# A change to a kernel

A Trainium2 kernel in raw Bass. Each change is traced through the code before it is run; then its result is given, and at the end why.

## The inputs

From the reference program:

~~~python
D_MODEL = 1024
BATCH = 1
SEQ = 256
DEPTH = 2
CHUNK = 64
N_MIXERS = 2
N_A_LAYERS = (DEPTH + 1) // 2
N_B_LAYERS = DEPTH // 2
N_VRES = max(N_B_LAYERS - 1, 0)
PLE_DIM = 256
D_FF = 2816
RMS_EPS = 1e-6
GMLP_BLOCK = 128
GMLP_WIDTH = 2 * D_MODEL
GMLP_GROUPS = 8
GMLP_GROUP_DIM = GMLP_WIDTH // GMLP_GROUPS
LN_EPS = 1e-5
RWKV_HEAD_DIM = 64
RWKV_HEADS = D_MODEL // RWKV_HEAD_DIM
DECAY_LORA = 64
AAA_LORA = 64
MV_LORA = 32
GATE_LORA = 160
GN_EPS = 64e-5
N_MIXERS_2 = 3
D_HEAD = 64
ROT_DIM = D_HEAD // 4
ROPE_THETA = 500000.0
NEG_INF = -1e30
N_NORMS = 8
A_PAIRS = ((128, 1), (512, 4), (2048, 16))
A_HEADS = 8
A_BLOCK = 64
B_HEADS = 16
B_KV_HEADS = 4
B_RADIUS = 128
B_BLOCK = 128
C_HEADS = 16
GRID_W = 64
NA_ROWS = 8
NA_COLS = 16
NA_QC = 16
NA_KC = 2 * NA_QC
_drawn_inputs = setup_inputs
def setup_inputs(seed=0):
    out = dict(first_inputs(seed))
    for name, value in second_inputs(seed + 1).items():
        if name != "x":
            out[name + "_2"] = value
    return out
def setup_inputs(seed=0):
    import zlib
    import numpy as np
    out = dict(_drawn_inputs(seed))
    spreads = {}
    factors = {'b_a0': 2.72, 'b_k_k': 8.0, 'b_sink_2': 8.0}
    for name, (base, spread) in spreads.items():
        noise = np.random.default_rng([zlib.crc32(name.encode()), seed]).standard_normal(out[name].shape)
        drawn = base * np.exp(spread * noise) if base else spread * noise
        out[name] = __import__('jax').numpy.asarray(drawn.astype(out[name].dtype))
    for name, factor in factors.items():
        out[name] = (out[name] * factor).astype(out[name].dtype)
    return out
~~~

## The kernel

This version passes the check below. Parts that the changes do not touch are left out, as marked.

~~~python
from contextlib import ExitStack
import numpy as np
import concourse.bass as bass
from concourse import mybir
F32 = mybir.dt.float32
F32R = mybir.dt.float32r
BF16 = mybir.dt.bfloat16
ALU = mybir.AluOpType
ACT = mybir.ActivationFunctionType
AX = mybir.AxisListType.X
P = 128
T = 2
S = T * P
# ... lines 14 to 23 left out
HD = 64
# ... lines 25 to 28 left out
N_RAW = 3
N_W = 7
N_FIRST = 6
STAGES = (("ffn", 0, 0, 0), ("gmlp", 0, 0, 0), ("ffn", 0, 0, 1), ("ple", 0, 0, 0),
# ... lines 33 to 64 left out
    same = a[:, None] // HD == a[None, :] // HD
# ... lines 66 to 81 left out
    def up(self, *key, by=1):
        assert key not in self.now, (self.name, key)
        self.value += by
        self.now[key] = self.value
        return self.sem, by
# ... lines 87 to 91 left out
    def wait_ge(self, count, *key):
        if self.final:
            value = count.said[key]
            if self.passed.get(count.name, 0) < value:
                self.passed[count.name] = value
                self.e.wait_ge(count.sem, value)
# ... lines 98 to 100 left out
class Nothing:
    def then_inc(self, *a):
        return self
    def matmul(self, *a, **k):
        return self
    def transpose(self, *a, **k):
        return self
    def activation(self, *a, **k):
        return self
# ... lines 110 to 117 left out
    def copy_predicated(self, *a, **k):
        return self
    def tensor_reduce(self, *a, **k):
        return self
    def tensor_copy(self, *a, **k):
        return self
    def reciprocal(self, *a, **k):
        return self
    def memset(self, *a, **k):
        return self
# ... lines 128 to 132 left out
        self.at, self.size, self.last = at, (k1 - k0) * n, last
class Layer:
    def __init__(self, nk, blocks, chunks, first, kc=4, pc=2, head=1, tail=1):
# ... lines 136 to 149 left out
        end = len(self.parts) - self.tail
        self.groups = [self.parts[:head]] + [[p] for p in self.parts[head:end]]
        if self.tail:
            self.groups.append(self.parts[end:])
        self.order = [(t, p) for group in self.groups for t in range(T) for p in group]
        self.steps = T * sum(p.k1 - p.k0 for p in self.parts)
        self.end = [max(p.j for p in self.parts if p.b == b) for b in range(len(blocks))]
def layers_of(A):
    layers, chunks = {}, []
    def add(n, name, nk, blocks, **k):
        first = sum(len(l.parts) for l in layers.values())
        layers[n, name] = Layer(nk, blocks, chunks, first, **k)
# ... lines 162 to 196 left out
class Net:
    def __init__(self, nc, A, out, ctx, stages):
        self.A, self.out, self.n_stages = A, out, stages
        self.layers, self.chunks = layers_of(A)
        self.parts = [p for l in self.layers.values() for p in l.parts]
        self.last_part = sum(len(l.parts) for (n, _), l in self.layers.items() if n < stages)
        self.all_chunks = sum(1 for c in self.chunks if c[3] < self.last_part)
        def at(name, offset, shape, dt):
            return nc.alloc_sbuf_tensor_at(name, shape, dt, offset=BASE + offset)
# ... lines 206 to 222 left out
        XO = o
# ... lines 224 to 245 left out
        self.PL = at("PL", o + 4096, [P, PD // P, S], F32R)
# ... lines 247 to 277 left out
        self.XL2 = at("rXL", EO + 40960, [P, DK, S], F32R)
        self.TH = at("rTH", AO, [P, 4, S], F32)
        self.RK = [at("rE0", PO + 4096, [P, 512], F32), at("rE1", JO, [P, 512], F32)]
        self.BT = at("rE2", BO + 6144, [P, 512], F32)
        c0 = self.layers[5, "out"].parts[0].chunk
        first, second = (RO + ((c0 + i) % N_RAW) * 8192 for i in (1, 2))
# ... lines 284 to 290 stand in the diff
        self.sL = [at(f"sLL{o}", AO + 2048 * o, [P, 4, 2, HD], F32) for o in range(2)]
        self.sY = [at(f"sYY{o}", PO + 2048 * o, [P, 4, 2, HD], F32) for o in range(2)]
        self.sM = [at(f"sMM{t}", BO + 4096 * t, [P, 8, 2, HD], F32) for t in range(T)]
        self.sA = [at(f"sSA{t}", first + 4096 * t, [P, 8, 2, HD], F32) for t in range(T)]
        self.sS = [at(f"sSS{i}", second + 2048 * i, [P, 8, HD], F32) for i in range(2)]
        self.dQT = at("dQT", EO, [P, 12, S], F32)
# ... lines 297 to 317 left out
        self.banks = [ctx.enter_context(nc.psum_tensor(f"bank{i}", [P, 1024], F32)) for i in range(4)]
# ... lines 319 to 333 left out
        self.used = [count(f"used{t}") for t in range(T)]
# ... lines 335 to 343 left out
        self.product = count("product")
        self.moved = count("moved")
        self.made = count("made")
        self.figured = count("figured")
        self.columns, self.used_columns, self.place = {}, 0, {}
        self.restart()
    def restart(self):
# ... lines 351 to 353 left out
        self.bank_busy = [[] for _ in range(8)]
        self.bc_busy = [[] for _ in range(3)]
# ... lines 356 to 388 left out
    def linear(self, pe, n, name, xh, xl, ready, until, during):
        layer = self.layers[n, name]
        step, pairs = 0, {}
        for t, p in layer.order:
# ... lines 393 to 414 left out
            m.then_inc(*self.used[t].up(p.j))
    def pe_turn_x(self, pe, n, t, b):
        bank = self.turn_bank(pe, ("x", n, t, b), (self.x_scaled, n, t, b))
# ... lines 418 to 428 left out
        bank = self.turn_bank(pe, ("hid", n, b), (self.hid_hi, n, b), (self.hid_lo, n, b))
# ... lines 430 to 450 left out
    def pe_start(self, pe):
        bank = self.turn_bank(pe, "gains", (self.consts, "gains"))
        pe.wait_ge(self.neg, "zero")
        zero = self.CT[1][:, 0, :]
        for i in range(9):
            pe.e.matmul(self.bank(5)[:, 0:P], zero, zero, start=True, stop=True)
# ... lines 457 to 464 left out
        bank = self.turn_bank(pe, "late", (self.consts, "late"))
# ... lines 466 to 470 left out
        bank = self.turn_bank(pe, ("p", n + 1), (self.p_hi, n + 1), (self.p_lo, n + 1))
# ... lines 472 to 479 left out
        def up(step):
            self.pe_turn_own(pe, n, step)
            if n == 0 and step == 30:
                self.pe_late(pe)
            if second and step == 40:
                self.pe_turn_p(pe, n)
            if step == 32:
                self.pe_turn_hidden(pe, n, 0)
            elif step >= 44 and (step - 44) % 16 == 0:
                self.pe_turn_hidden(pe, n, (step - 44) // 16 + 1)
# ... lines 490 to 509 left out
    def round(self, act, j):
# ... lines 511 to 514 left out
        if j >= N_W:
            act.wait_ge(self.used[1], j - N_W)
        for c0, c1, key in self.pieces(j):
            act.e.activation(self.wh[j % N_W][:, c0:c1], self.raw[p.chunk % N_RAW][:, p.at + c0:p.at + c1],
                             ACT.Copy).then_inc(*self.rounded.up(*key))
# ... lines 520 to 524 left out
    def act_x_hi(self, act, n, t, b):
        act.wait_ge(self.x_scaled, n, t, b)
        act.e.activation(self.XH[:, 4 * b:4 * b + 4, t * P:(t + 1) * P], self.CT[b][:, :, :], ACT.Copy).then_inc(
# ... lines 528 to 551 left out
    def act_out(self, act, n):
# ... lines 553 to 555 left out
        for i, p in enumerate(layer.parts):
# ... lines 557 to 559 left out
            if i == half - 1:
                for t in range(T):
                    act.wait_ge(self.used[t], layer.end[0])
# ... lines 563 to 575 left out
    def act_square_out(self, act, n, t, ss):
        layer = self.layers[n, "out"]
        act.wait_ge(self.used[t], layer.end[1])
# ... lines 579 to 583 left out
    def act_start(self, act):
# ... lines 585 to 588 left out
        act.e.activation(self.GT[:, 0, :], self.bank(self.place["turn", "gains"])[:, 0:P], ACT.Copy).then_inc(
# ... lines 590 to 598 left out
    def act_late(self, act):
        bank = self.bank(self.place["turn", "late"])
        act.wait_ge(self.turned, "late")
        act.e.activation(self.GT[:, 1, :], bank[:, 0:P], ACT.Copy).then_inc(*self.consts.up("gains2"))
        act.e.activation(self.MT[:, 0:56], bank[:, P:P + 56], ACT.Copy).then_inc(*self.consts.up("late"))
    def act_hidden(self, act, n, b):
        bank = self.bank(self.place["turn", ("hid", n, b)])
        act.wait_ge(self.turned, "hid", n, b)
        act.e.activation(self.AH[:, 2 * b:2 * b + 2, :], bank.rearrange("p (k s) -> p k s", k=2), ACT.Copy).then_inc(
            *self.hid_hi.up(n, b))
    def act_p(self, act, n):
        bank = self.bank(self.place["turn", ("p", n + 1)])
        act.wait_ge(self.turned, "p", n + 1)
        act.e.activation(self.PH[:, :, :], bank.rearrange("p (k s) -> p k s", k=2), ACT.Copy).then_inc(
            *self.p_hi.up(n + 1))
    def act_ffn(self, act, n):
        layer = self.layers[n, "up"]
        sc = self.cols(2 * T, "sc", n)
        for i, p in enumerate(layer.parts):
# ... lines 618 to 627 left out
            if i % 4 == 3:
                b = i // 4
                for t in range(T):
                    act.wait_ge(self.used[t], layer.end[b])
# ... lines 632 to 637 left out
    def act_ple(self, act, n):
        layer = self.layers[n, "embed"]
        for i, p in enumerate(layer.parts):
# ... lines 641 to 644 left out
            for t in range(T):
                act.wait_ge(self.used[t], layer.end[i])
                act.wait_ge(self.resid, n - 1, t, 1)
                act.e.activation(self.TMP[:, t, i, 0:512], self.pair((n, "embed", i))[t], ACT.Copy).then_inc(
# ... lines 649 to 666 left out
    def act_gate(self, act, n, b, t):
# ... lines 668 to 670 left out
        act.wait_ge(self.used[t], layer.end[b])
# ... lines 672 to 687 left out
    def dve_x_scale(self, dve, n, t, b):
        block, c = self.gains(n)
        bank = self.bank(self.place["turn", ("x", n, t, b)])
        g = self.GT[:, block, c + 4 * b:c + 4 * b + 4].unsqueeze(2).broadcast_to([P, 4, P])
# ... lines 692 to 695 left out
        if STAGES[n][0] == "dilated":
            dve.e.tensor_tensor(self.CT[b][:, :, :].rearrange("p k (c b) -> p k c b", c=4), bank.rearrange(
                "p (k b c) -> p k c b", k=4, c=4),
                self.GT[:, block, c + 4 * b:c + 4 * b + 4].unsqueeze(2).unsqueeze(2).broadcast_to([P, 4, 4, 32]),
# ... lines 700 to 773 left out
    def dve_start(self, dve):
        dve.e.memset(self.CT[1][:, 0, :], 0.0).then_inc(*self.neg.up("zero"))
# ... lines 776 to 786 left out
        bank = self.bank(self.place["turn", ("hid", n, b)])
# ... lines 788 to 792 left out
        bank = self.bank(self.place["turn", ("p", n + 1)])
# ... lines 794 to 900 left out
    def pool_ffn(self, pool, n):
        _, block, layer, i = STAGES[n]
# ... lines 903 to 924 left out
    def load(self, sp, c):
        src, k, n, _ = self.chunks[c]
        to = self.raw[c % N_RAW][:, 0:k * n].rearrange("p (k n) -> p k n", k=k)
# ... lines 928 to 932 left out
        if c < N_RAW:
            to = to.rearrange("p k (s n) -> p k s n", s=2)
            for k0, count in ((0, self.d_early[c]), (2, self.d_raw[c])):
                keys = ((0,), (1,)) if k0 == 0 else (("half", c), (c,))
                for s in range(2):
                    sp.e.dma_start(to[:, k0:k0 + 2, s, :], src[:, k0:k0 + 2, s, :]).then_inc(*count.up(*keys[s], by=16))
            return
        if len(src.shape) == 4:
            to = to.rearrange("p k (s n) -> p k s n", s=2)
            sp.e.dma_start(to[:, :, 0, :], src[:, :, 0, :]).then_inc(*self.d_raw[c % N_RAW].up("half", c, by=16))
            to, src = to[:, :, 1, :], src[:, :, 1, :]
        sp.e.dma_start(to, src).then_inc(*self.d_raw[c % N_RAW].up(c, by=16))
# ... lines 945 to 1012 left out
        bank = self.turn_bank(pe, ("y", q), (self.moved, "y", q), (self.made, "yl", q))
# ... lines 1014 to 1020 left out
    def act_gmlp(self, act, n):
# ... lines 1022 to 1024 left out
        for i, p in enumerate(layer.parts):
            self.act_own(act, n, i)
            if i == 5:
                for q in range(2):
                    act.wait_ge(self.turned, "ws", q)
                    act.e.activation(self.gW[:, 4 * q:4 * q + 4, :], self.bank(self.place["turn", ("ws", q)]).rearrange(
                        "p (g i) -> p g i", g=4), ACT.Copy).then_inc(*self.moved.up("ws", q))
# ... lines 1032 to 1062 left out
    def act_gmlp_turned(self, act, c):
        for q in (2 * c, 2 * c + 1):
            act.wait_ge(self.turned, "y", q)
            act.e.activation(self.gYH[:, 2 * q:2 * q + 2, :], self.bank(self.place["turn", ("y", q)]).rearrange(
                "p (k s) -> p k s", k=2), ACT.Copy).then_inc(*self.moved.up("y", q))
    def dve_gmlp(self, dve, n):
# ... lines 1069 to 1071 left out
        for i, p in enumerate(layer.parts):
# ... lines 1073 to 1081 left out
            if i == 17 or i != 19 and i % 4 == 3:
                b = 4 if i == 17 else i // 4
                bias = self.place["bc", ("bias", b // 2)]
                for t in range(T):
                    dve.wait_ge(self.used[t], layer.end[b])
# ... lines 1087 to 1139 left out
    def pool_gmlp(self, pool, n):
        A = self.A
        pool.wait_ge(self.used[1], self.layers[n - 1, "out"].end[1])
# ... lines 1143 to 1214 left out
        bank = self.turn_bank(pe, "rsp", (self.moved, "rsp"))
# ... lines 1216 to 1222 left out
        banks = [self.take_bank(pe, 2 * pair + u, (self.made, "dmasked", i, u)) for u in range(2)]
# ... lines 1224 to 1236 left out
        banks = [self.turn_bank(pe, ("dpt", i, u), (self.moved, "dpt", i, u)) for u in range(2)]
# ... lines 1238 to 1250 left out
        banks = [self.take_bank(pe, 2 * pair + e, (self.moved, "o", t, e), (self.made, "o", t, e)) for e in range(2)]
# ... lines 1252 to 1275 left out
    def act_dilated(self, act, n):
        layer = self.layers[n, "in"]
        rs = self.cols(T, "rsp", n)
        def take(b):
            for t in range(T):
                to = self.dVD[:, t, b - 6, :] if b >= 6 else self.TMP[:, t, b % 2, 0:512]
                act.wait_ge(self.used[t], layer.end[b])
# ... lines 1283 to 1287 left out
                act.e.activation(to, self.pair((n, "in", b))[t], ACT.Copy, scale=rs[:, t:t + 1]).then_inc(
                    *self.moved.up("qkv", b, t))
        first, last = self.DIL_FIRST, len(layer.parts)
        for i, p in enumerate(layer.parts[:first]):
            self.act_own(act, n, i)
            if i == 1:
                act.e.activation(self.dCP[:, :].rearrange("p (c b) -> p c b", c=4), self.ident[:, :].rearrange(
                    "p (b c) -> p c b", c=4), ACT.Copy).then_inc(*self.moved.up("dcp"))
            if i == 3:
                act.wait_ge(self.product, "rsp")
                act.e.activation(rs, self.bank(self.place["turn", "rsp"])[:, 0:T], ACT.Copy).then_inc(
# ... lines 1299 to 1302 left out
        for k in range(first, last + 1):
# ... lines 1304 to 1312 left out
            if 1 <= i <= 8:
                for u in range(2):
                    act.wait_ge(self.turned, "dpt", i - 1)
                    act.e.activation(self.dPT[i - 1][:, u, :], self.bank(self.place["turn", ("dpt", i - 1, u)]),
                                     ACT.Copy).then_inc(*self.moved.up("dpt", i - 1, u))
        for t in range(T):
            act.wait_ge(self.product, "o", t)
            for e in range(2):
                act.e.activation(self.dil_out(self.XH, t, e), self.dil_sum(t, e), ACT.Copy).then_inc(
# ... lines 1322 to 1333 left out
    def act_dil_out(self, act, n):
        layer = self.layers[n, "out"]
        ss = self.cols(2 * T, "out", n)
        def weight(b, t):
            act.wait_ge(self.used[t], layer.end[b])
# ... lines 1339 to 1418 left out
    def dve_dil_qk(self, dve, b):
        to = self.dQT if b < 3 else self.dKT
# ... lines 1421 to 1425 left out
    def pool_dilated(self, pool, n):
        pool.wait_ge(self.used[1], self.layers[n - 1, "out"].end[1])
# ... lines 1428 to 1496 left out
    def pe_gqa_turn(self, pe, i):
        pp = self.qPS[i % 4]
        for kt in range(2):
            bank = self.turn_bank(pe, ("gpt", i, kt), (self.made, "gpt", i) if kt == 0 else (self.moved, "gpt", i))
            pe.wait_ge(self.figured, "gpr", i)
# ... lines 1502 to 1508 left out
        bank = self.take_bank(pe, k, (self.moved, "go", i), (self.made, "go", i))
# ... lines 1510 to 1516 left out
    def act_gqa(self, act, n):
        layer = self.layers[n, "in"]
        rs = self.cols(T, "rs", n)
        def take(b):
            to = self.qKT if b == 0 else self.qQT
            for p in (0, 2):
                act.wait_ge(self.turned, "gqk", b, p)
                c = p if b == 0 else 4 * (b - 1) + p
                act.e.activation(to[:, c:c + 2, :], self.bank(self.place["turn", ("gqk", b, p)]).rearrange(
                    "p (i s) -> p i s", i=2), ACT.Copy).then_inc(*self.moved.up("qk", b, p))
        for i, p in enumerate(layer.parts):
# ... lines 1528 to 1543 left out
            if i % 4 == 3:
                b = i // 4
                c = (2, 0, 1)[b]
                for t in range(T):
                    act.wait_ge(self.used[t], layer.end[b])
# ... lines 1549 to 1565 left out
    def act_gqa_turned(self, act, i):
# ... lines 1567 to 1569 left out
        act.e.activation(self.qPT[i % 2][:, 1, :, :], self.bank(self.place["turn", ("gpt", i, 1)]).rearrange(
            "p (j n) -> p j n", n=P), ACT.Copy).then_inc(*self.moved.up("gpt", i))
    def act_gqa_out(self, act, i):
        kv, t = i // 2, i % 2
        act.wait_ge(self.product, "go", i)
        act.e.activation(self.XH[:, 2 * kv:2 * kv + 2, t * P:(t + 1) * P], self.bank(
            self.place["go", i])[:, 0:S].rearrange("p (a s) -> p a s", a=2), ACT.Copy).then_inc(*self.moved.up("go", i))
# ... lines 1577 to 1653 left out
    def pool_gqa(self, pool, n):
        pool.wait_ge(self.used[1], self.layers[n - 1, "out"].end[1])
# ... lines 1656 to 1661 left out
        for i in range(8):
# ... lines 1663 to 1666 left out
            m.then_inc(*self.figured.up("gpr", i))
# ... lines 1668 to 1690 left out
        bank = self.turn_bank(pe, ("h", t, q), (self.made, "ht", t, q))
# ... lines 1692 to 1712 left out
    def pe_beside_r(self, pe, step):
        if step == 15:
# ... lines 1715 to 1719 left out
            for k in range(DK):
                for part in (1, 0):
                    m = pe.e.matmul(self.bank(6)[self.HALF[part], 0:S], self.W1[1 + part][:, k, :],
                                    self.LO[1 - (part == 0)][:, k, :], start=(k == 0), stop=(k == DK - 1))
            m.then_inc(*self.product.up("lora", "aw"))
        if step in (18, 22, 26, 30):
# ... lines 1726 to 1729 left out
            for part, which in enumerate("aw"):
                h = self.HALF[part]
# ... lines 1732 to 1761 left out
    def act_normed(self, act, t):
        act.wait_ge(self.rs, "h", t)
        act.e.activation(self.hn[:, t, :], self.H[:, t, :], ACT.Copy, scale=self.cols(T, "hss")[:, t:t + 1]).then_inc(
            *self.moved.up("hn", t))
    def act_mixed(self, act, m, t, q):
        ks, at = self.mixed_at(m, t, q)
        act.wait_ge(self.made, "mixed", m, t, q)
        act.e.activation(self.rwkv_input(m)[0][:, ks, at], self.mixed(m, t, q).rearrange(
            "p (k s) -> p k s", s=at.stop - at.start), ACT.Copy).then_inc(*self.moved.up("xm", m, t, q))
    def act_rwkv_in(self, act, n):
# ... lines 1772 to 1778 left out
        for name, to in (("k", self.K), ("r", self.R), ("v", self.VV)):
            layer = self.layers[n, name]
            for i, p in enumerate(layer.parts):
# ... lines 1782 to 1790 left out
                if i % 4 == 3:
                    for t in range(T):
                        act.wait_ge(self.used[t], layer.end[p.b])
                        act.e.activation(to[:, t, p.b * 512:(p.b + 1) * 512], self.pair((n, name, p.b))[t], ACT.Copy).then_inc(
                            *self.moved.up(name, p.b, t))
    def act_beside_k(self, act, i):
# ... lines 1797 to 1803 left out
        if i == 7:
# ... lines 1805 to 1811 left out
            act.e.activation(th[:, 0, 0:S], th[:, 0, 0:S], ACT.Copy, scale=0.5, bias=0.5)
            act.e.activation(th[0:64, 1, 0:P], th[0:64, 1, 0:P], ACT.Copy, scale=0.5, bias=0.5).then_inc(
                *self.moved.up("th", "g"))
    def act_beside_r(self, act, i):
        th = self.TH
        if i == 0:
            act.wait_ge(self.used[1], self.layers[5, "k"].end[1])
        if i == 3:
            act.wait_ge(self.product, "lora", "aw")
            act.e.activation(th[0:64, 2, 0:S], self.bank(6)[0:64, 0:S], ACT.Copy)
# ... lines 1822 to 1828 left out
    def act_rates(self, act, b, t):
        for which, to in (("a", self.AA), ("w", self.LW)):
            x = to[:, t, b * 512:(b + 1) * 512]
            act.wait_ge(self.made, "sig", which, b, t)
            act.e.activation(x, x, ACT.Tanh, scale=0.5).then_inc(*self.moved.up("sig", which, b, t))
        for which, to, f in (("a", self.AA, 0.5), ("w", self.LW, -0.5 * EXP_HALF)):
            x = to[:, t, b * 512:(b + 1) * 512]
            act.wait_ge(self.moved, "sig", which, b, t)
            act.e.activation(x, x, ACT.Copy, scale=f, bias=f).then_inc(
                *self.moved.up("aa" if which == "a" else "lw", *(() if (b, t) == (1, 1) else (b, t))))
    def act_beside_v(self, act, i):
        if i == 0:
            self.act_rates(act, 1, 1)
        if 1 <= i < 5:
            b, t = divmod(i - 1, 2)
            act.wait_ge(self.product, "lora2", "g", b, t)
            act.e.activation(self.GG[:, t, b * 512:(b + 1) * 512], self.bank(6 + t), ACT.Copy).then_inc(
# ... lines 1846 to 1848 left out
    def act_decay(self, act, t, b, to):
        banks = [self.bank(i) for i in self.place["decay", t, b]]
# ... lines 1851 to 1856 left out
        act.e.activation(to[0], banks[0], ACT.Exp).then_inc(*self.moved.up("e1", t, b))
        act.e.activation(to[1], banks[0], ACT.Exp, scale=-1.0).then_inc(*self.moved.up("e2", t, b))
        act.wait_ge(self.product, "decay", t, b, 1)
        act.e.activation(to[2], banks[1], ACT.Exp).then_inc(*self.moved.up("decay", t, b))
# ... lines 1861 to 1868 left out
    def dve_gained_h(self, dve, n, t, q):
        HT = self.HT
        block, c = self.gains(n)
        g = self.GT[:, block, c + 4 * q:c + 4 * q + 4].unsqueeze(2).broadcast_to([P, 4, P])
        k, at = slice(4 * q, 4 * q + 4), t * P
# ... lines 1874 to 1878 left out
        k, at = slice(4 * q, 4 * q + 4), t * P
# ... lines 1880 to 1886 left out
    def dve_mix(self, dve, m, t, q):
        i = 4 * (1, 0, 2).index(m) + 2 * t + q if m < 2 else 0
        ks, at = self.mixed_at(m, t, q)
        to = self.mixed(m, t, q).rearrange("p (k s) -> p k s", s=at.stop - at.start)
# ... lines 1891 to 1900 left out
        for j, k in enumerate(range(ks.start, ks.stop)):
            x = dve.e.scalar_tensor_tensor(to[:, j, :], self.DX[:, k, at], self.MT[:, m * DK + k:m * DK + k + 1],
# ... lines 1903 to 1905 left out
        ks, at = self.mixed_at(m, t, q)
# ... lines 1907 to 1937 left out
    def dve_mix_small(self, dve, which, k0, k1):
        m, to = {"g": (5, 0), "w": (3, 1), "a": (4, 0)}[which]
        for k in range(k0, k1):
            dve.e.scalar_tensor_tensor(self.LO[to][:, k, :], self.DX[:, k, :], self.MT[:, m * DK + k:m * DK + k + 1],
# ... lines 1942 to 1956 left out
    def dve_beside_r(self, dve, i):
# ... lines 1958 to 1961 left out
        if i == 1:
            dve.wait_ge(self.used[1], self.layers[5, "k"].end[1])
# ... lines 1964 to 1971 left out
    def dve_rates(self, dve, b, t):
        for part, (which, to) in enumerate((("a", self.AA), ("w", self.LW))):
# ... lines 1974 to 1976 left out
            dve.e.tensor_tensor(to[:, t, b * 512:(b + 1) * 512], self.bank(6 + part),
# ... lines 1978 to 2022 left out
    def dve_unit(self, dve, t):
        KK, inv = self.KK, self.rSM[:, 32 + 16 * t:48 + 16 * t]
        dve.wait_ge(self.figured, "inv", t)
        dve.wait_ge(self.made, "kk", t)
        dve.e.tensor_tensor(self.per_head(KK[:, t, :]), self.per_head(KK[:, t, :]),
                            inv.unsqueeze(2).broadcast_to([P, NH, HD]), ALU.mult).then_inc(*self.made.up("unitk", t))
# ... lines 2029 to 2031 left out
        c, at = slice(h * 512, (h + 1) * 512), 64 + 16 * t + 8 * h
# ... lines 2033 to 2038 left out
    def dve_decay(self, dve, t, b, es):
        c = slice(b * 512, (b + 1) * 512)
        R, K, AA, KK = (x[:, t, c] for x in (self.R, self.K, self.AA, self.KK))
# ... lines 2042 to 2049 left out
    def pool_rwkv(self, pool, n):
# ... lines 2051 to 2055 left out
        pool.wait_ge(self.used[1], self.layers[n - 1, "out"].end[1])
# ... lines 2057 to 2063 left out
        for t in range(T):
            pool.wait_ge(self.made, "n2max", t)
            pool.e.tensor_tensor(self.rSM[:, 32 + 16 * t:48 + 16 * t], self.rSM[:, 16 * t:16 + 16 * t], self.NEG[:, 0:16],
                                 ALU.pow).then_inc(*self.figured.up("inv", t))
        self.pool_rwkv_scan(pool)
        self.n_bc = 2
        self.bc_busy[2] = [(self.figured, "plus", 1, 1)]
# ... lines 2071 to 2080 left out
    def sp_rwkv_in(self, sp):
# ... lines 2082 to 2085 left out
        sp.wait_ge(self.used[1], self.layers[n - 1, "out"].end[1])
# ... lines 2087 to 2105 left out
    UNITS = ((0, 0), (1, 1), (0, 1), (1, 0))
    HALF = (slice(0, HD), slice(HD, P))
# ... lines 2108 to 2113 left out
        for lv in range(1, 6):
# ... lines 2115 to 2127 left out
        for lv in range(1, 6):
# ... lines 2129 to 2137 left out
    def scan_pair(self, pe, key, *until):
        fixed = {("seen", 2, 0): 1, ("seen", 2, 1): 2, ("state", 2): 1, ("seen", 3, 0): 1, ("yo", 1): 2}
        i = fixed.get(key, self.n_scan % 4)
        if key not in fixed:
            self.n_scan += 1
        self.place["scan", key] = i
        return [self.take_bank(pe, 2 * i + b, *until) for b in range(2)]
    def scan_banks(self, *key):
        return self.banks[self.place["scan", key]]
# ... lines 2147 to 2187 left out
    def pe_scan_decays(self, pe, i):
        bank, _ = self.scan_pair(pe, ("scl", i), (self.moved, "scl", i))
# ... lines 2190 to 2195 left out
    def pe_scan_turn_in(self, pe, t, o):
        for h, (x, y) in enumerate(((self.KK, self.R), (self.AA, self.K))):
            banks = self.scan_pair(pe, ("tt", t, o, h), (self.moved, "tt", t, o) if h == 0 else (self.made, "tt", t, o))
# ... lines 2199 to 2204 left out
    def pe_scan_gram(self, pe, t, o):
# ... lines 2206 to 2208 left out
        banks = self.scan_pair(pe, ("l", t, o), (self.made, "l", t, o))
        for r in range(4):
            for e, x in self.UNITS:
                h, toks = self.HALF[x], slice(e * HD, e * HD + HD)
                m = pe.e.matmul(banks[x][self.HALF[e], r * HD:(r + 1) * HD], A[h, 4 * o + r, 0, toks], B[h, r, 0, toks],
                                start=True, stop=True)
        m.then_inc(*self.product.up("l", t, o))
        for i, name in enumerate(("lm", "kr")):
            banks = self.scan_pair(pe, (name, t, o), (self.made, name, t, o))
            for r in range(4):
                for e, x in self.UNITS:
                    h, toks = self.HALF[x], slice(e * HD, e * HD + HD)
                    m = pe.e.matmul(banks[x][self.HALF[e], r * P:(r + 1) * P].rearrange("p (i n) -> p i n", i=2),
                                    B[h, r, i, toks], A[h, 4 * o + r, 0:2, toks], start=True, stop=True)
            m.then_inc(*self.product.up(name, t, o))
    def pe_scan_krv(self, pe, t, o):
        banks = self.scan_pair(pe, ("krv", t, o), (self.moved, "rh", t, o))
# ... lines 2226 to 2229 left out
        for r in range(4):
            for e, x in self.UNITS:
                h = self.HALF[e]
                m = pe.e.matmul(banks[x][self.HALF[e ^ x], r * HD:(r + 1) * HD], self.KR0[o][h, r, x, :],
                                self.VV[h, t, self.scan_head(o, r, x)], start=True, stop=True)
        m.then_inc(*self.product.up("krv", t, o))
    def pe_scan_level_a(self, pe, t, o, lv):
        L, Y = self.sL[o], self.sY[o]
        bank, _ = self.scan_pair(pe, ("x", t, o, lv), (self.moved, "x", t, o, lv))
        pe.wait_ge(self.made, "y", t, o, lv - 1)
        pe.wait_ge(self.made, "l", t, o)
# ... lines 2241 to 2247 stand in the diff
                m = pe.e.matmul(banks[e][self.HALF[x], r * HD:(r + 1) * HD], L[h, r, x, :], Y[h, r, x, :], start=True,
# ... lines 2249 to 2263 stand in the diff
        banks = self.scan_pair(pe, ("bt", t, o), (self.moved, "bt", t, o))
        pe.wait_ge(self.made, "y", t, o, 5)
        for r in range(4):
            for e, x in self.UNITS:
                h = self.HALF[e]
                m = pe.e.matmul(banks[e][self.HALF[x], r * HD:(r + 1) * HD], self.KK[h, t, self.scan_head(o, r, x)],
                                Y[h, r, x, :], start=True, stop=True)
        m.then_inc(*self.product.up("bt", t, o))
        banks = self.scan_pair(pe, ("sa0", t, o), (self.moved, "sa0", t, o))
        pe.wait_ge(self.moved, "rh", t, o)
        for r in range(4):
            for e, x in self.UNITS:
                h = self.HALF[e]
                m = pe.e.matmul(banks[x][self.HALF[e ^ x], r * HD:(r + 1) * HD], Y[h, r, x, :],
                                self.sA[t][h, 4 * o + r, x, :], start=True, stop=True)
        m.then_inc(*self.product.up("sa0", t, o))
    def pe_scan_seen(self, pe, c):
        t, e = c // 2, c % 2
        S = self.sS[c % 2]
        for o in range(2):
            if o == 0 or c < 3:
                banks = self.scan_pair(pe, ("seen", c, o), (self.made, "sa", c, 1 if c == 3 else o))
            pe.wait_ge(self.moved, "bt", t, 1)
            pe.wait_ge(self.made, "s", c, o)
            for r in range(4 * o, 4 * o + 4):
                for x in range(2):
                    h = self.HALF[x]
                    m = pe.e.matmul(banks[x][self.HALF[e], r * HD:(r + 1) * HD], self.TT01[t][h, r, 0, e * HD:(e + 1) * HD],
# ... lines 2292 to 2294 left out
    def pe_scan_state(self, pe, c):
        t, e = c // 2, c % 2
        h = self.HALF[e]
        banks = self.scan_pair(pe, ("state", c), (self.made, "s", c + 1, 1))
        for o in range(2):
            for x in range(2):
                for r in range(4):
                    cols = self.scan_head(o, r, x)
                    pe.e.matmul(banks[o][self.HALF[x], r * HD:(r + 1) * HD], self.K[h, t, cols], self.VV[h, t, cols],
                                start=(r == 0), stop=False, skip_group_check=True)
        for o in range(2):
# ... lines 2306 to 2309 left out
            for x in range(2):
                for r in range(4):
                    m = pe.e.matmul(banks[o][self.HALF[x], r * HD:(r + 1) * HD], self.AA[h, t, self.scan_head(o, r, x)],
                                    self.sA[t][h, 4 * o + r, x, :], start=False, stop=(r == 3), skip_group_check=True)
            m.then_inc(*self.product.up("u", c, o))
    def pe_scan_yo(self, pe, t):
        banks = self.scan_pair(pe, ("yo", t), (self.made, "centred_y", t, 1) if t else (self.moved, "yo", 0, 1))
        pe.wait_ge(self.made, "kr", t, 1)
        for e in range(2):
            c = 2 * t + e
            if c:
                pe.wait_ge(self.made, "s", c, 1)
                for r in range(8):
                    for x in range(2):
                        h = self.HALF[x]
                        m = pe.e.matmul(banks[x][self.HALF[e ^ (x if t == 0 else 0)], r * HD:(r + 1) * HD],
# ... lines 2326 to 2330 left out
        if t == 0:
            for r in range(8):
                for i in range(2):
                    for e, x in self.UNITS:
                        h, o = self.HALF[e], r // 4
                        out = banks[x][self.HALF[e ^ x], r * HD:(r + 1) * HD]
# ... lines 2337 to 2344 left out
        for i in range(2):
            for r in range(8):
                for e, x in self.UNITS[2 * i:2 * i + 2]:
                    h, o = self.HALF[e], r // 4
# ... lines 2349 to 2357 left out
        bank = self.turn_bank(pe, ("ro", t, q), (self.moved, "ro", t, q), (self.made, "ro", t, q))
# ... lines 2359 to 2363 left out
    def act_rwkv_scan(self, act, n):
        act.wait_ge(self.used[1], self.layers[n, "v"].end[1])
        act.wait_ge(self.made, "kd", 1)
        for kind, *a in self.scan_steps() + list(self.SCAN_TAIL):
            if kind == "tt":
# ... lines 2369 to 2372 left out
                act.e.activation(self.TT01[t][:, 4 * o:4 * o + 4, :, :].rearrange("p r i n -> p i r n"),
                                 self.scan_banks("tt", t, o, 0).rearrange("p (i r n) -> p i r n", i=2, r=4),
                                 ACT.Copy).then_inc(*self.moved.up("tt", t, o))
            elif kind == "krv":
                act.wait_ge(self.left, self.layers[n, "out"].parts[5].j)
                self.act_scan_halves(act, "krv", "rh", *a)
            elif kind == "level_a":
                t, o, lv = a
                act.wait_ge(self.product, "x", t, o, lv)
                if lv == 1:
# ... lines 2383 to 2388 stand in the diff
                act.e.activation(self.TT01[t][:, 4 * o:4 * o + 4, 0, :].rearrange("p r (e n) -> p e r n", e=2),
                                 self.scan_banks("bt", t, o).rearrange("p (e c) -> p e c", e=2)[:, :, 0:256].rearrange(
                                     "p e (r n) -> p e r n", r=4), ACT.Copy).then_inc(*self.moved.up("bt", t, o))
                self.act_scan_halves(act, "sa0", "sa0", t, o)
            elif kind == "yo" and a == [0]:
                t, = a
                act.wait_ge(self.product, "yo", t)
                for o in range(2):
                    to = self.R[:, t, o * 512:(o + 1) * 512].rearrange("p (r x n) -> p x r n", r=4, x=2)
                    for x, h, at in self.MIRROR:
                        m = act.e.activation(to[h, x, :, :], self.scan_banks("yo", t).rearrange(
                            "p (x r n) -> p x r n", x=2, r=8)[at, x, 4 * o:4 * o + 4, :], ACT.Copy)
                    m.then_inc(*self.moved.up("yo", t, o))
            elif kind == "scl":
                i, = a
                act.wait_ge(self.product, "scl", i)
                act.e.activation(self.rSM[:, 192 + 6 * i:198 + 6 * i], self.scan_banks("scl", i)[:, 0:6], ACT.Exp).then_inc(
# ... lines 2406 to 2414 left out
            elif kind == "turn":
                t, q = a
                act.wait_ge(self.turned, "ro", t, q)
                act.e.activation(self.XH[:, 4 * q:4 * q + 4, t * P:(t + 1) * P], self.bank(
                    self.place["turn", ("ro", t, q)]).rearrange("p (k s) -> p k s", k=4), ACT.Copy).then_inc(
                    *self.moved.up("ro", t, q))
        self.act_out(act, n)
    def act_scan_halves(self, act, of, to, t, o):
        act.wait_ge(self.product, of, t, o)
        for x, h, at in self.MIRROR:
            m = act.e.activation(self.sA[t][h, 4 * o:4 * o + 4, x, :], self.scan_banks(of, t, o)[
                at, x * 512:x * 512 + 256].rearrange("p (r n) -> p r n", r=4), ACT.Copy)
        m.then_inc(*self.moved.up(to, t, o))
    def dve_rwkv_scan(self, dve, n):
        dve.wait_ge(self.d_one["masks"])
        for kind, *a in self.scan_steps() + list(self.SCAN_TAIL):
            if kind == "tt":
                t, o = a
                dve.wait_ge(self.product, "tt", t, o, 1)
                dve.e.tensor_copy(self.TT23[o][:, :, :, :].rearrange("p r i n -> p i r n"), self.scan_banks(
                    "tt", t, o, 1).rearrange("p (i r n) -> p i r n", i=2, r=4)).then_inc(*self.made.up("tt", t, o))
                if (t, o) == (0, 0):
                    self.leave(dve, self.layers[n, "out"].parts[5].j)
            elif kind == "part":
                self.leave(dve, self.layers[n, "out"].parts[a[0]].j)
            elif kind == "gram":
                self.dve_scan_gram(dve, *a)
# ... lines 2442 to 2461 stand in the diff
                t, h = c // 2, self.HALF[c % 2]
                for o in range(2):
                    x = self.sA[t][h, 4 * o:4 * o + 4, :, :].rearrange("p r x n -> p x r n")
                    banks = self.scan_banks("seen", c, 0 if c == 3 else o)
                    dve.wait_ge(self.product, "seen", c, 1 if c == 3 else o)
                    dve.wait_ge(self.moved, "sa0", t, o)
# ... lines 2468 to 2473 left out
            elif kind in ("centre", "gain", "var", "scale", "add"):
                self.dve_scan_norm(dve, kind, *a)
            elif kind == "turn":
                t, q = a
                hi, lo = (x[:, 4 * q:4 * q + 4, t * P:(t + 1) * P] for x in (self.XH, self.XL))
                dve.wait_ge(self.moved, "ro", t, q)
# ... lines 2480 to 2485 stand in the diff
        m = self.rMK[:, i, :].bitcast(mybir.dt.uint16) if bits else self.rMK[:, i, :]
        return m.unsqueeze(1).unsqueeze(1).broadcast_to([P, 2, 4, HD])
    def dve_scan_gram(self, dve, t, o):
        def units(x):
            return x.rearrange("p r x n -> p x r n")
        dve.wait_ge(self.product, "l", t, o)
        dve.wait_ge(self.product, "lora2", "g", 1, 1)
        dve.e.tensor_tensor(units(self.sL[o][:, :, :, :]), self.scan_banks("l", t, o).rearrange(
            "p (x c) -> p x c", x=2)[:, :, 0:256].rearrange("p x (r n) -> p x r n", r=4), self.scan_mask(0),
            ALU.mult).then_inc(*self.made.up("l", t, o))
        lm, kr = (self.scan_banks(name, t, o).rearrange("p (x r i n) -> p x r i n", x=2, r=4, i=2) for name in ("lm", "kr"))
        dve.wait_ge(self.product, "lm", t, o)
        dve.wait_ge(self.figured, "yinit", t, o)
        dve.e.copy_predicated(units(self.sY[o][:, :, :, :]), self.scan_mask(4, True), lm[:, :, :, 0, :]).then_inc(
# ... lines 2500 to 2508 left out
    def dve_scan_state(self, dve, c):
        S, N = self.sS[c % 2], self.sS[(c + 1) % 2]
# ... lines 2511 to 2513 left out
        for o in range(2):
            r = slice(4 * o, 4 * o + 4)
            f = self.rSM[:, 192:216].rearrange("p (r c) -> p r c", c=3)[:, r, c:c + 1].broadcast_to([P, 4, HD])
            u = self.scan_banks("state", c)[:, o * 512:o * 512 + 256].rearrange("p (r n) -> p r n", r=4)
# ... lines 2518 to 2534 left out
    def dve_scan_norm(self, dve, kind, t, h):
        c = slice(h * 512, (h + 1) * 512)
        def wide(x):
            return x.unsqueeze(2).broadcast_to([P, 8, HD])
        x, sq, at = self.R[:, t, c], self.K[:, t, c], 16 * t + 8 * h
        mean, var = self.rSM[:, 128 + at:136 + at], self.rSM[:, 160 + at:168 + at]
        if kind == "centre":
# ... lines 2542 to 2544 left out
            else:
                y = self.scan_banks("yo", t).rearrange("p (x r n) -> p r x n", x=2, r=8)[:, 4 * h:4 * h + 4, :, :]
# ... lines 2547 to 2552 left out
            dve.e.tensor_tensor(x.rearrange("p (r x n) -> p r x n", r=4, x=2), y, mean.rearrange(
                "p (r x) -> p r x", x=2).unsqueeze(3).broadcast_to([P, 4, 2, HD]), ALU.subtract).then_inc(
                *self.made.up("centred_y", t, h))
        elif kind == "gain":
            dve.wait_ge(self.figured, "gl", t, h)
# ... lines 2558 to 2564 left out
        elif kind == "scale":
            dve.wait_ge(self.rs, "gn", t, h)
            dve.wait_ge(self.made, "yg", t, h)
            dve.e.tensor_tensor(self.per_head(x), self.per_head(x), wide(var), ALU.mult).then_inc(
                *self.made.up("yn", t, h))
        else:
            dve.wait_ge(self.made, "yn", t, h)
# ... lines 2572 to 2577 stand in the diff
                t, o = a
                if t:
                    pool.wait_ge(self.product, "sa0", 0, o)
                else:
                    pool.wait_ge(self.made, "decay", 0, 1)
                    pool.wait_ge(self.product, "lora2", "g", 1, 1)
                pool.e.tensor_copy(self.sY[o][:, :, :, :].rearrange("p r x n -> p (r x) n"), self.rMK[:, 3, :].unsqueeze(
                    1).broadcast_to([P, 8, HD])).then_inc(*self.figured.up("yinit", t, o))
            elif kind == "bonus":
# ... lines 2587 to 2594 left out
                pool.e.tensor_tensor(self.per_head(bn), self.per_head(self.VV[:, t, c]), self.rSM[:, at:at + 8].unsqueeze(
                    2).broadcast_to([P, 8, HD]), ALU.mult).then_inc(*self.figured.up("bonus", t, h))
                pool.wait_ge(self.d_one["lnx1"])
                pool.wait_ge(self.figured, "bonus", t, h)
                pool.e.tensor_tensor(bn, bn, self.bct[2][:, c], ALU.add).then_inc(*self.figured.up("plus", t, h))
                pool.wait_ge(self.moved, "g", 1, 1)
                pool.wait_ge(self.figured, "plus", t, h)
                pool.e.tensor_tensor(bn, bn, gg, ALU.mult).then_inc(*self.figured.up("bonusg", t, h))
                pool.wait_ge(self.d_one["lnx0"])
                pool.wait_ge(self.figured, "bonusg", t, h)
                pool.e.tensor_tensor(gg, gg, self.W2[:, c], ALU.mult).then_inc(*self.figured.up("gl", t, h))
# ... lines 2606 to 2610 left out
    def tensor(self, e, final):
        pe = On(e, final)
        self.pe_start(pe)
        for n, (kind, *_) in enumerate(STAGES[:self.n_stages]):
# ... lines 2615 to 2627 left out
    def scalar(self, e, final):
        act = On(e, final)
        self.act_start(act)
        for n, (kind, *_) in enumerate(STAGES[:self.n_stages]):
# ... lines 2632 to 2644 left out
    def vector(self, e, final):
        dve = On(e, final)
        self.dve_start(dve)
        for n, (kind, *_) in enumerate(STAGES[:self.n_stages]):
# ... lines 2649 to 2661 left out
    def gpsimd(self, e, final):
        pool = On(e, final)
        self.pool_start(pool)
        for n, (kind, *_) in enumerate(STAGES[:self.n_stages]):
# ... lines 2666 to 2710 left out
~~~

## The check

Each version is built for the chip and then run in the instruction-level simulator with its race detector on. The run must end, and the outputs must be finite and agree with the reference within bounds. A version can fail by a data race, a semaphore race, a deadlock, NaN or inf, wrong values, a read of memory that it has not written, or a refusal by the build. The simulator fills memory that was never written with NaN and refuses most reads of bytes that still belong to an earlier tile.

## Change 1, to the kernel above

~~~diff
--- before.py
+++ after.py
@@ -284,7 +284,7 @@
         self.TT01 = [at(f"sTA{t}", (TO + 8192, EO + 24576)[t], [P, 8, 2, P], F32) for t in range(T)]
         self.TT23 = [at(f"sTB{o}", XO + 4096 * o, [P, 4, 2, P], F32) for o in range(2)]
         self.sX = [at(f"sXX{o}", XO + 8192 + 4096 * o, [P, 4, P], F32) for o in range(2)]
-        self.sW = [at(f"sWW{o}", XO + 10240 + 4096 * o, [P, 2, 4, 32], F32) for o in range(2)]
+        self.sW = [at(f"sWW{o}", XO + 10240 + 4096 * o, [P, 2, 2, 4, 32], F32) for o in range(2)]
         self.KR0 = [at(f"sKR{o}", XO + 8192 + 4096 * o, [P, 4, 2, HD], F32) for o in range(2)]
         self.KR1 = [[at(f"sKQ{t}{o}", spot, [P, 4, 2, HD], F32) for o, spot in enumerate(spots)] for t, spots in
                     enumerate(((second + 4096, second + 6144), (AO + 4096, JO)))]
@@ -2241,7 +2241,7 @@
         for r in range(4):
             m = pe.e.transpose(bank[:, r * P:(r + 1) * P], Y[:, r, :, :].rearrange("p x n -> p (x n)"), self.ident[:, :])
         m.then_inc(*self.product.up("x", t, o, lv))
-        banks = self.scan_pair(pe, ("w", t, o, lv), (self.made, "w", t, o, lv))
+        banks = self.scan_pair(pe, ("w", t, o, lv), (self.made, "w", t, o, lv), (self.moved, "w", t, o, lv))
         for r in range(4):
             for e, x in self.UNITS:
                 h = self.HALF[e]
@@ -2249,15 +2249,15 @@
                                 stop=True)
         m.then_inc(*self.product.up("w", t, o, lv))
     def pe_scan_level_b(self, pe, t, o, lv):
-        banks = self.scan_pair(pe, ("y", t, o, lv), (self.made, "y", t, o, lv))
+        bank, _ = self.scan_pair(pe, ("y", t, o, lv), (self.made, "y", t, o, lv))
         pe.wait_ge(self.moved, "x", t, o, lv)
+        pe.wait_ge(self.figured, "zero", o)
         pe.wait_ge(self.made, "w", t, o, lv)
+        pe.wait_ge(self.moved, "w", t, o, lv)
         for r in range(4):
-            for e, x in self.UNITS:
-                h = self.HALF[x]
-                m = pe.e.matmul(banks[x][self.HALF[e], r * HD:(r + 1) * HD].rearrange("p (d n) -> p d n", d=2),
-                                self.sX[o][h, r, e * HD:(e + 1) * HD], self.sW[o][h, e, r, :].unsqueeze(1).broadcast_to(
-                                    [HD, 2, 32]), start=True, stop=True)
+            for e in range(2):
+                m = pe.e.matmul(bank[self.HALF[e], r * HD:(r + 1) * HD].rearrange("p (x n) -> p x n", x=2),
+                                self.sX[o][:, r, e * HD:(e + 1) * HD], self.sW[o][:, e, :, r, :], start=True, stop=True)
         m.then_inc(*self.product.up("y", t, o, lv))
     def pe_scan_fin(self, pe, t, o):
         Y = self.sY[o]
@@ -2383,6 +2383,9 @@
                     act.wait_ge(self.product, "krv", t, o)
                 act.e.activation(self.sX[o][:, :, :], self.scan_banks("x", t, o, lv)[:, 0:512].rearrange(
                     "p (r n) -> p r n", r=4), ACT.Copy).then_inc(*self.moved.up("x", t, o, lv))
+                act.wait_ge(self.product, "w", t, o, lv)
+                to, w = self.scan_right_w(t, o, lv, 1)
+                act.e.activation(to, w, ACT.Copy).then_inc(*self.moved.up("w", t, o, lv))
             elif kind == "fin":
                 t, o = a
                 act.wait_ge(self.product, "bt", t, o)
@@ -2442,20 +2445,17 @@
             elif kind == "level_a":
                 t, o, lv = a
                 dve.wait_ge(self.product, "w", t, o, lv)
-                w = self.scan_banks("w", t, o, lv).rearrange("p (e c) -> p e c", e=2)[:, :, 0:256]
-                dve.e.tensor_copy(self.sW[o][:, :, :, :].rearrange("p e r (g b) -> p e (r g) b", b=2 ** lv), w.rearrange(
-                    "p e (g i b) -> p e g i b", i=2, b=2 ** lv)[:, :, :, 1, :]).then_inc(*self.made.up("w", t, o, lv))
+                to, w = self.scan_right_w(t, o, lv, 0)
+                dve.e.tensor_copy(to, w).then_inc(*self.made.up("w", t, o, lv))
             elif kind == "level_b":
                 t, o, lv = a
                 dve.wait_ge(self.product, "y", t, o, lv)
                 b = 2 ** lv
                 mask = self.scan_right(self.rMK[:, 4 + lv, :].bitcast(mybir.dt.uint16), lv)
-                for x in range(2):
-                    m = dve.e.copy_predicated(
-                        self.sY[o][:, :, x, :].rearrange("p r (g i b) -> p r g i b", i=2, b=b)[:, :, :, 1, :],
-                        mask.unsqueeze(1).broadcast_to([P, 4, 32 // b, b]),
-                        self.scan_banks("y", t, o, lv)[:, x * 512:x * 512 + 256].rearrange(
-                            "p (r d g b) -> p r d g b", r=4, d=2, b=b)[:, :, 0, :, :])
+                m = dve.e.copy_predicated(
+                    self.sY[o][:, :, :, :].rearrange("p r x (g i b) -> p (r x) g i b", i=2, b=b)[:, :, :, 1, :],
+                    mask.unsqueeze(1).broadcast_to([P, 8, 32 // b, b]),
+                    self.scan_banks("y", t, o, lv)[:, 0:256].rearrange("p (r g b) -> p r g b", r=8, b=b))
                 m.then_inc(*self.made.up("y", t, o, lv))
             elif kind == "seen":
                 c, = a
@@ -2480,6 +2480,11 @@
                 dve.e.tensor_tensor(lo, self.bank(self.place["turn", ("ro", t, q)]).rearrange("p (k s) -> p k s", k=4),
                                     hi.bitcast(F32), ALU.subtract).then_inc(*self.made.up("ro", t, q))
         self.dve_out(dve, n)
+    def scan_right_w(self, t, o, lv, x):
+        h, b = self.HALF[x], 2 ** lv
+        w = self.scan_banks("w", t, o, lv)[h, :].rearrange("p (e c) -> p e c", e=2)[:, :, 0:256]
+        return (self.sW[o][h, :, x, :, :].rearrange("p e r (g b) -> p e (r g) b", b=b),
+                w.rearrange("p e (g i b) -> p e g i b", i=2, b=b)[:, :, :, 1, :])
     def scan_right(self, x, lv):
         return x.rearrange("p (g i b) -> p g i b", i=2, b=2 ** lv)[:, :, 1, :]
     def scan_mask(self, i, bits=False):
@@ -2572,6 +2577,11 @@
             dve.wait_ge(self.figured, "bonusg", t, h)
             dve.e.tensor_tensor(x, x, self.scan_bonus(t)[:, c], ALU.add).then_inc(*self.made.up("yd", t, h))
     def pool_rwkv_scan(self, pool):
+        pool.wait_ge(self.used[1], self.layers[5, "v"].end[1])
+        for o in range(2):
+            for x in range(2):
+                m = pool.e.memset(self.sW[o][self.HALF[x], :, 1 - x, :, :], 0.0)
+            m.then_inc(*self.figured.up("zero", o))
         pool.wait_ge(self.d_one["masks"])
         for kind, *a in self.scan_steps() + list(self.SCAN_TAIL):
             if kind == "gram":
~~~

### Trace

1. The hunks, in order.
- Hunk 1: `sW[o]` grows from `[P, 2, 4, 32]` to `[P, 2, 2, 4, 32]` F32, at the same offset `XO + 10240 + 4096 * o`.
- Hunk 2: the `("w", t, o, lv)` bank pair gets a second release key, `(self.moved, "w", t, o, lv)`.
- Hunk 3: `pe_scan_level_b` uses one bank, waits also on `figured "zero" o` and `moved "w"`, and issues 8 matmuls over 128 partitions in place of 16 over 64.
- Hunk 4: ScalarE copies the upper partition half of the "w" banks into `sW[o]` and raises `moved "w"`.
- Hunk 5: VectorE copies only the lower half; "level_b" becomes one `copy_predicated` from columns 0:256.
- Hunk 6: new helper `scan_right_w`.
- Hunk 7: GpSimd zeroes the off-diagonal blocks of `sW[o]` once and raises `figured "zero" o`.

2. Space of `sW`. The new size is 2·2·4·32·4 = 2048 bytes per partition. `sW[0]` covers XO+10240..12288 and `sW[1]` XO+14336..16384. `sX[o]` and `KR0[o]` are 4·128·4 = 2048 bytes at XO+8192..10240 and XO+12288..14336. `TT23` covers XO+0..8192. Does `sW[0]` now run into `sX[1]`? It ends at 12288, exactly where `sX[1]` begins. No scan buffer is overlapped. The newly used bytes are XO+11264..12288 and XO+15360..16384. Which earlier tensors (XH, XL or others) lie in XO+8192..16384 is in the lines left out (206 to 245).

3. Values of level_b. Old: `banks[x][HALF[e], r*64 + d*32 + n]` = sum over k in `HALF[x]` of `sX[k, r, e*64+m] * sW[k, e, r, n]`, and only d = 0 was read. New: `bank[HALF[e], r*64 + x*32 + n]` = sum over all 128 k of `sX[k, r, e*64+m] * sW[k, e, x, r, n]`. `scan_right_w` writes `sW[o][HALF[x], :, x]`, and the memset zeroes `sW[o][HALF[x], :, 1 - x]`. So column block x is nonzero only on `HALF[x]`, and the sum equals the old one. `sX[o][:, :, :]` is written whole by ScalarE under `moved "x"`, so both halves are finite. Byte check: within a row, (e, x) sits at e·1024 + x·512; zeros and data occupy disjoint blocks on each half, and both copies leave the zero blocks alone for all t and lv.

4. Shapes of the copies. Source: `[64, 2, 256]` split `(g i b)`; lv = 1 gives g = 64, b = 2, and after `i = 1` the shape `[64, 2, 64, 2]`. Destination: `r (g b)` with 32 = 16·2, `(r g)` = 64, strides 32 and 2 elements, which merge since 16·2 = 32. For lv = 3: source g = 16, destination 4·4 = 16. For lv = 5: source g = 4, destination 4·1 = 4. All agree, with three free dimensions. ScalarE reads PSUM partitions 64:128 and writes F32 to SBUF partitions 64:128, which is legal.

5. The single `copy_predicated`. Destination `p (r x) g b` has shape `[P, 8, 32//b, b]`; `(r x)` merges with strides 128 and 64. Source columns 0:256 split with r = 8 into blocks of 32, and block index 2r + x sits at column r·64 + x·32, the layout of step 3. For r = 3, x = 1 the columns are 224:256, the last written. Both SBUF operands start at partition 0. Three free dimensions, as the old form had.

6. PSUM use of the new matmuls. For r = 0, e = 0 the output is partitions 0:64, columns 0:64; e = 1 takes partitions 64:128. All contract over 128 partitions, so there is one row tile, and the row-tile bank rule is not touched. Each has `start=True, stop=True` and overwrites; the clearing of written-bits leaves data, as the Trainium skill's PSUM — Partial Sum Buffer states. The moving operand `sW[o][:, e, :, r, :]` is `[128, 2, 32]` = 64 columns, matching the output `[64, 2, 32]`. The second bank of the pair is taken, left unused, and released under the same `made "y"` key.

7. Do ScalarE and VectorE collide on the "w" banks? Both wait on `product "w"` and then read both banks with no order between them. VectorE reads partitions 0:64 (quadrants 0, 1) and ScalarE 64:128 (quadrants 2, 3). The same PSUM page says two engines collide on the same bank and quadrant, while different quadrants of one bank run clean. The pair is released only after both `made "w"` and `moved "w"`, so the next TensorE write follows both readers. The granularity of the simulator's detector is something the Trainium skill does not say.

8. Overwrite of `sW[o]` at the next level. ScalarE's write at lv waits `product "w" lv`. That increment sits on the last matmul of level_a at lv, which is issued after `made "y" lv-1`, itself after `product "y" lv-1`, the last reader of `sW[o]`. For lv = 1, t = 1 the wait is `made "y" (1, o, 0)`; the earlier level_b matmuls precede on TensorE, and the Trainium skill's TensorE: Matmul & The Clock Gate gives matmuls completing in program order. TensorE's read waits on both copies. This chain holds in both directions.

9. The memsets. `pool.wait_ge(self.used[1], self.layers[5, "v"].end[1])` comes first. By `self.order`, t = 1 of the last group is the last work of layer "v", so the matmuls reading that layer's inputs are complete; `act_rwkv_scan` opens with the same wait before scan buffers are filled. The increment is on the second memset of each o only. The first (x = 0) writes partitions 0:64 and the second 64:128, on different Q7 cores, and neither reads the other's output. Is the first done when the second signals? Every core takes the instructions in FIFO order and completion needs all eight cores, so cores 0 to 3 have passed the first before answering the second. TensorE waits `figured "zero" o` before reading. Against the VectorE and ScalarE copies the bytes are disjoint, by step 3. Whether a late non-TensorE access to XO+10240..16384 is outstanding at the memset depends on lines left out.

10. Counts and cycles. The keys `("zero", o)` and `("w", t, o, lv)` on `moved` are each raised once, so `assert key not in self.now` holds; `figured` is raised only by GpSimd and `moved` only by ScalarE in the printed lines. `product "w"` follows `product "x"` on TensorE and needs only an older bank release, so ScalarE's new wait cannot depend on its own later work. GpSimd now stalls until layer "v" ends; its later work ("yinit", "bonus") belongs to the scan, and its `"inv"` increments precede the stall.

11. Weighing. Space, shapes, values and the semaphore chains close on printed lines. The possible faults, in order: a race report for the two engines reading the "w" banks together, then a race between the early memset and an older user of the XO bytes. Neither is shown by the printed code. The riskiest new access is ScalarE's read in `scan_right_w`, closed by `[h, :]` with `h = self.HALF[x]`, which puts the engines on different quadrants. The forecast is a pass.

Verdict before the run: it passes the check (chance of passing: 66 in 100).

### Result

The version failed with a data race.

~~~text
RaceCondition: Serialization hazard (Pool instruction with Q7 core 4 writing SBUF partitions 64-79 then Pool instruction with Q7 core 0 writing SBUF partitions 64-79): the earlier instruction is Pool instruction #97 and engine Pool is only synchronized with Pool instructions through #96 when the current instruction issues; two Q7 cores both reading, or both writing, the same 16 SBUF partitions at the same time can corrupt data and hang the Pool engine (seen on trn2 hardware). Make the Pool engine wait for the earlier instruction's completion before it issues the current one.
Earlier instruction:
I-15341 :  PL TensorTensor wait:S[made]>=114 out=[dt.float32@rSM_103_set+48:[[256, 128], [1, 16]]] in=[dt.float32@rSM_103_set+16:[[256, 128], [1, 16]], dt.float32@NEG_53_set:[[32, 128], [1, 16]]] op=AluOpType.pow  update:S[figured]++1
Current instruction:
I-15344 :  PL Memset out=[dt.float32@sWW0_128_set+32768:[[512, 64], [256, 2], [1, 128]]] mode=Const constant=0  update:S[figured]++1
~~~

## Trying a fix

The earlier instruction, Pool #97, is the `ALU.pow` for `("inv", 1)`: its output starts at partition 0, so core 4 writes partitions 64-79. The current one is `memset` on `sW[0][self.HALF[1], ...]`. Cores are counted from the operand's start partition, here 64, so core 0 writes 64-79. Step 9 gave the two memset halves to different cores; cores 0 to 3 serve both. `used[1]` does not order #97 before them, and Pool is synchronized only through #96. The new half-partition memsets set it off. The same slip lies behind them: `yinit` writes partitions 64-79 with core 4 while core 0 may still be in a memset. A repair that keeps the half-partition memsets needs a Pool wait or an explicit drain on both sides: here waits, on `("inv", 1)` before and `("zero", 1)` after. A full-partition memset would instead need new VectorE and ScalarE waits.

~~~diff
--- before.py
+++ after.py
@@ -2579,8 +2579,10 @@
     def pool_rwkv_scan(self, pool):
         pool.wait_ge(self.used[1], self.layers[5, "v"].end[1])
+        pool.wait_ge(self.figured, "inv", 1)
         for o in range(2):
             for x in range(2):
                 m = pool.e.memset(self.sW[o][self.HALF[x], :, 1 - x, :, :], 0.0)
             m.then_inc(*self.figured.up("zero", o))
+        pool.wait_ge(self.figured, "zero", 1)
         pool.wait_ge(self.d_one["masks"])
         for kind, *a in self.scan_steps() + list(self.SCAN_TAIL):
~~~

The first wait completes #97 before any memset issues; the second completes all four before a later Pool instruction. Among the memsets, the same cores serve the same partitions. Both waits are on increments issued earlier by Pool itself, so neither closes a cycle, and no count or byte changes. The remaining risk is a fault hidden behind this one: an older user of the bytes at `XO`, likely finished with layer "v", or the concurrent reads of the "w" banks. A pass is likelier. Chance of passing: 77 in 100.

The patched version passed the check.

The run confirms that the added order clears the reported hazard; the patched version was not run on a chip. It cures the fault and keeps the whole change. The wait on `("zero", 1)` was not tested alone, since the failing run stopped before `yinit`. Given up is the overlap of GpSimd's own work: the x = 0 memsets also wait for the pow, and later Pool work waits for all four. The remark above that a full-partition memset would need new VectorE and ScalarE waits is not borne out by the printed code. `dve_scan_gram` already waits for `figured` at `("yinit", t, o)`, a count that includes both `"zero"` increments, and ScalarE's copy follows VectorE's `made "y"` through `product "w"`.

## Why change 1 failed

The deciding rule comes from the message: two Q7 cores may not both read, or both write, the same 16 partitions at once, whatever the bytes. The Trainium skill's GPSIMD Engine Reference says consecutive Pool instructions are no barrier between cores. Before the change the printed neighbours, the pow and `yinit`, both spanned 128 partitions, so one core served each group. The message reports corruption and hangs on trn2; a chip was not run.

The trace in hindsight. Step 9 went wrong at "on different Q7 cores": it applied the fixed core mapping to an operand that starts at partition 64. The step set the memsets against each other, TensorE, the copies and older users of the same bytes.

No step compared them with their GpSimd neighbours, such as the pow printed just above `self.pool_rwkv_scan(pool)`. Step 10 came close with "its `"inv"` increments precede the stall", which rules out a cycle but does not show that the pow has completed when the memsets issue. In the failing version the printed code shows no GpSimd wait on `figured "inv", 1`, and `HALF[1]` gives the start at 64.

The numbers of steps 2 to 5 recount correctly. Step 11's "the semaphore chains close on printed lines" was false for the same reason, and neither its list of faults nor its "riskiest new access" names the hazard. The patched version keeps both of the risks that it did list, the split reads of the "w" banks and the memsets behind the `used[1]` wait, and the checker objected to neither. Step 11's "Space" was also too strong: the older users of the bytes at `XO` are in left-out lines, as step 2 says, so only the run speaks for that risk.

To carry over. When a change adds a GpSimd compute instruction, count its cores from the start partition of each SBUF operand, and check the GpSimd instructions before and after it that read or write the same partitions in any tensor. Where different cores would both read, or both write, the same 16 partitions, either GpSimd waits for the earlier instruction's completion before it issues the later one, or the operands are placed so that the same core serves those partitions in both.
